# A change to a kernel

A Trainium2 kernel in raw Bass. Each change is traced through the code before it is run; then its result is given, and at the end why.

## The inputs

From the reference program:

~~~python
D_MODEL = 1024
BATCH = 1
SEQ = 256
DEPTH = 2
D_MIX = D_MODEL
D_GROUP = D_MIX // 4
HEAD_DIM = 64
RET_HEADS = D_GROUP // HEAD_DIM
ML_HEADS = D_GROUP // HEAD_DIM
CHUNK = 128
S5_CH = 16
S5_GROUPS = D_GROUP // S5_CH
S5_STATE = 64
HY_ORDER = 2
HY_EMB = 33
HY_BANDS = (HY_EMB - 1) // 2
HY_FFN = 64
HY_FAST_DECAY = 0.3
HY_SLOW_DECAY = 1.5
HY_TARGET = 1e-2
SHORT_CONV = 3
D_FF = 2816
N_EXPERTS = 8
TOP_K = 2
D_FF_EXPERT = 3584
ROPE_BASE = 10000.0
EPS = 1e-5
DN_ALPHA = (2 * DEPTH) ** 0.25
DN_BETA = (8 * DEPTH) ** -0.25
N_DENSE = (DEPTH + 1) // 2
N_MOE = DEPTH // 2
RET_COLS = 4 * D_GROUP
S5_COLS = D_GROUP
HY_COLS = (HY_ORDER + 1) * D_GROUP
ML_COLS = 4 * D_GROUP + 4 * ML_HEADS
D_IN = RET_COLS + S5_COLS + HY_COLS + ML_COLS
kernel_name = "hybrid_parallel_heads_encoder"
~~~

The reference program's inputs, by name, type and shape:

~~~text
x: float32 [1, 256, 1024]
ln_in_w: float32 [1024]
ln_in_b: float32 [1024]
w_in: float32 [2, 1024, 3088]
w_out: float32 [2, 1024, 1024]
ret_gn_w: float32 [2, 256]
s5_a_re: float32 [2, 2, 16, 64]
s5_a_im: float32 [2, 2, 16, 64]
s5_log_dt: float32 [2, 2, 16]
s5_b_re: float32 [2, 16, 64, 16]
s5_b_im: float32 [2, 16, 64, 16]
s5_c_re: float32 [2, 2, 16, 16, 64]
s5_c_im: float32 [2, 2, 16, 16, 64]
s5_d: float32 [2, 256]
s5_w_glu: float32 [2, 256, 256]
hy_conv_w: float32 [2, 3, 768]
hy_conv_b: float32 [2, 768]
hy_w1: float32 [2, 33, 64]
hy_b1: float32 [2, 64]
hy_w2: float32 [2, 64, 64]
hy_b2: float32 [2, 64]
hy_w3: float32 [2, 64, 1024]
hy_freq: float32 [2, 64]
hy_bias: float32 [2, 2, 256]
ml_conv_w: float32 [2, 3, 512]
ml_conv_b: float32 [2, 512]
ml_gate_b: float32 [2, 4, 4]
ml_gn_w: float32 [2, 256]
ln1_w: float32 [2, 1024]
ln1_b: float32 [2, 1024]
ln2_w: float32 [2, 1024]
ln2_b: float32 [2, 1024]
ffn_w1: float32 [1, 1024, 2816]
ffn_w3: float32 [1, 1024, 2816]
ffn_w2: float32 [1, 2816, 1024]
moe_router: float32 [1, 1024, 8]
moe_w1: float32 [1, 8, 1024, 3584]
moe_w3: float32 [1, 8, 1024, 3584]
moe_w2: float32 [1, 8, 3584, 1024]
~~~

## The kernel

This version passes the check below. Parts that the changes do not touch are left out, as marked.

~~~python
import math
from contextlib import ExitStack
import numpy as np
import concourse.bass as bass
from concourse import mybir
F32 = mybir.dt.float32
F32R = mybir.dt.float32r
I32 = mybir.dt.int32
ALU = mybir.AluOpType
ACT = mybir.ActivationFunctionType
AX = mybir.AxisListType
P = 128
D = 1024
L = 256
TT = L // P
KT = D // P
# ... lines 17 to 22 left out
D_FF = 2816
# ... lines 24 to 27 left out
FC = 256
NC_FF = D_FF // FC
NC_E = D_FFE // FC
SLOTS = 4
SLOT = 3 * KT * FC
MIX = KT * 512
CH = NE * NC_E
HS = KT // 2
UPW = 2 * KT * FC
# ... lines 37 to 39 left out
MOE_SLOTS = (2, 3, 0, 1)
UNITS = (0, 8, 9, 10, 11, 1, 2, 3, 12, 6, 7, 4, 5)
POS = {u: p for p, u in enumerate(UNITS)}
# ... lines 43 to 50 left out
MAGIC = 12582912.0
TURN = 6.2831850
INV2PI = 1.0 / (2.0 * math.pi)
# ... lines 54 to 65 left out
PAR, PAR_W = columns([
    ("s5_c", 2 * 16 * 32), ("s5_b", 512), ("glu", 512), ("hy_w3", 1024), ("hy_w12", 64), ("gate_w", KT * 16),
    ("router", KT * NE), ("gate_b", 16), ("a_re", 16), ("a_im", 16), ("log_dt", 16), ("conv", 10 * 4), ("hy_bias", 4),
    ("ret_gn", 2), ("ml_gn", 2), ("s5_d", 2), ("hy_b1", 1), ("hy_b2", 1), ("hy_freq", 1)])
def trunk(nc, x, ln, const, par, w_in, w_out, ffn, moe, tab, out):
    ctx = ExitStack()
    with ctx:
# ... lines 73 to 84 left out
        ring = [sb(f"ring{i}", [P, SLOT]) for i in range(SLOTS)]
        h = sb("h", [P, TT, D])
        lnb = sb("lnb", [P, 2 * D])
        cst = sb("cst", [P, CONST_W])
        pr = sb("pr", [P, PAR_W])
        hT = sb("hT", [P, KT, L])
# ... lines 91 to 94 left out
        yT = sb("yT", [P, KT, L])
        spec = sb("spec", [P, 2, TT, 512])
        sc = sb("sc", [P, 2048])
        small = sb("small", [P, 360])
        over = sb("over", [P, 8], I32)
        def over_sb(name, under, first, shape):
            return nc.alloc_sbuf_tensor_at(name, shape, F32R, offset=place_of[under] + 4 * first)
        xs = f"ring{SPLIT_SLOT}"
# ... lines 103 to 108 stand in the diff
        assert UPW <= CONST["rot_c"][0] and 2 * KT * P <= PAR["gate_w"][0]
        ex_up_hi = over_sb("ex_up_hi", "cst", 0, [P, KT, 2 * FC])
        assert all(place_of[f"ring{i}"] == place_of["ring0"] + 4 * i * SLOT for i in range(SLOTS))
        win = [nc.alloc_sbuf_tensor_at(f"win{i}", [P, MIX], F32, offset=place_of["ring0"] + 4 * i * MIX)
               for i in range(3)]
        ring_lo = [over_sb(f"ring_lo{i}", f"ring{i}", 0, [P, SLOT]) for i in range(SLOTS)]
        ex_x = [[over_sb(f"ex_x{i}_{n}", a, q * KT * P, [P, KT, P]) for q, n in enumerate(("hi", "lo"))]
                for i, a in enumerate(("cv", "pr", "lnb"))]
        assert 3 * D <= PAR["gate_w"][0]
        y_hi, y_lo = over_sb("y_hi", "yT", 0, [P, D]), over_sb("y_lo", "pr", 2 * D, [P, D])
        assert CONST["pick"][0] == CONST["pos"][0] + 2 * L and H * P == 512
        h_hi = [over_sb("h_hi0", "yT", D, [P, D]), over_sb("h_hi1", "cst", CONST["pos"][0], [P, D])]
        h_lo = over_sb("h_lo", "h", 0, [P, TT, D])
        pick_x = over_sb("pick_x", "sc", 1024, [P, TT, 2 * P])
        place = [over_sb(f"place{i}", "sc", 1536 + i * 256, [P, L]) for i in range(2)]
# ... lines 124 to 127 left out
        def W(name, rows=P):
            a, b = PAR[name]
            return pr[0:rows, a:b]
# ... lines 131 to 138 left out
        conv_w = W("conv").rearrange("p (t j) -> p t j", j=4)
# ... lines 140 to 152 left out
        yTf = yT[:, :, :].rearrange("p k n -> p (k n)")
        hy_t = [yTf[:, i * 512:(i + 1) * 512] for i in range(4)]
        g4 = ring[3][0:H, 0:1024].rearrange("p (k n) -> p k n", k=4)
        lf = ring[3][0:H, 1024:1536].rearrange("p (k n) -> p k n", k=2)
        ex = ring[3][0:H, 1536:2048].rearrange("p (k n) -> p k n", k=2)
        acum = ring[3][0:H, 2048:2560].rearrange("p (k n) -> p k n", k=2)
        brow = ring[3][0:H, 2560:3072].rearrange("p (k n) -> p k n", k=2)
        crow = ring[3][0:H, 3072:3584].rearrange("p (k n) -> p k n", k=2)
        nmrow = ring[3][0:H, 3584:4096].rearrange("p (k n) -> p k n", k=2)
# ... lines 162 to 164 left out
        def s5_table(i):
            src = ring[3][:, i * 1024:(i + 1) * 1024] if i < 6 else ring[2][:, (i - 2) * 1024:(i - 1) * 1024]
            return src.rearrange("p (s d n) -> p s d n", s=2, d=2)
        s5_work = [ring[2][:, q * 1024:(q + 1) * 1024].rearrange("p (s d n) -> p s d n", s=2, d=2) for q in range(4)]
        s5z = ring[2][:, 512:1024].rearrange("p (t n) -> p t n", t=2)
        s5s = ring[2][:, 1024:1536].rearrange("p (t n) -> p t n", t=2)
# ... lines 171 to 184 left out
        s5c = W("s5_c").rearrange("p (r j c) -> p r j c", r=2, c=32)
        s5b = W("s5_b").rearrange("p (t r m) -> p t r m", t=2, r=2)
# ... lines 187 to 195 left out
        s5v = [sm(168 + 16 * i, 16) for i in range(11)]
# ... lines 197 to 209 left out
        LAST = ((0, 0), (1, 0), (0, 1), (1, 1))
        LAST_BANK = (6, 7, 4, 5)
        s_id, s_cst, s_par, s_ln = sem("identity_in"), sem("const_in"), sem("params_in"), sem("ln_in")
        s_x = [sem(f"x_in{t}") for t in range(TT)]
        s_pos = sem("positions_in")
# ... lines 215 to 228 left out
        c_dt, c_th, c_exp, c_cos = sem("s5_dt"), sem("s5_theta"), sem("s5_abs"), sem("s5_abar")
        t_ph, t_tab = sem("tab_phase"), sem("tab_sin")
        t_st = [sem(f"tab_stored{i}") for i in range(2)]
# ... lines 232 to 251 left out
        d_x, d_uh, d_ul, d_up, d_sil, d_pr, d_mh, d_mid, d_wh, d_dn = (
# ... lines 253 to 273 left out
        def ff_use(i):
            return FF_SLOTS[i % 3], 16 * (i // 3 + 1)
# ... lines 276 to 279 left out
        def bank_evacuated(eng, l, p):
# ... lines 281 to 283 left out
            elif u < 6:
                eng.wait_ge(cv_ev, 5 * l + (1, 2, 3, 4, 5)[u - 1])
            elif u < 8:
                eng.wait_ge(rot_ev, 2 * l + u - 5)
            elif u < 10:
                eng.wait_ge(vg_ev, 2 * l + u - 7)
            elif u < 12:
# ... lines 291 to 297 stand in the diff
        @block.sync
        def _(sp):
            def load_ff(i):
                s, _ = ff_use(i)
                if i >= 3:
                    sp.wait_ge(freed, i - 2)
                sp.dma_start(ring[s][:, :], ffn[i]).then_inc(loaded[s], 16)
# ... lines 305 to 311 left out
            def load_up(c, chunk):
                s = MOE_SLOTS[c % SLOTS]
                sp.dma_start(ring[s][:, 0:UPW], chunk[:, 0:UPW]).then_inc(up_in[s], 16)
            def load_w2(c, chunk):
                s = MOE_SLOTS[c % SLOTS]
                sp.dma_start(ring[s][:, UPW:SLOT], chunk[:, UPW:SLOT]).then_inc(w2_in[s], 16)
# ... lines 318 to 320 left out
            def load_ln(n):
# ... lines 322 to 324 left out
                elif n == 4:
                    sp.wait_ge(e_uu, 2 * NC_E * 6)
                elif n:
# ... lines 328 to 335 left out
            sp.dma_start(pr[:, :], par[0]).then_inc(s_par, 16)
# ... lines 337 to 350 left out
            sp.dma_start(pr[:, :], par[1]).then_inc(s_par, 16)
            sp.wait_ge(mix_ready, 2)
            load_ff(2)
            for i in range(3, NC_FF):
# ... lines 355 to 358 left out
            for q in range(2):
                sp.wait_ge(t_st[q], 16 * 4)
            sp.wait_ge(freed, 10)
            sp.dma_start(ring[2][:, 4096:SLOT].rearrange("p (i m) -> p i m", i=2),
                         tab[1, 6:8].rearrange("i p m -> p i m")).then_inc(s_tab[1], 16)
            sp.wait_ge(freed, 11)
            sp.dma_start(ring[3][:, :].rearrange("p (i m) -> p i m", i=6),
                         tab[1, 0:6].rearrange("i p m -> p i m")).then_inc(s_tab[0], 16)
            sp.wait_ge(d_dn, 2 * NC_FF)
# ... lines 368 to 413 left out
        def _(po):
            nc.gpsimd.memset(mhalf, -0.5).then_inc(init, 1)
            po.wait_ge(init, 1)
            for n in range(NLN):
                if n in (1, 3):
# ... lines 419 to 424 left out
                    for i in range(8):
                        po.wait_ge(b_x, 2 * (8 * l + i + 1))
                        T = s5_table(i)
# ... lines 428 to 437 left out
        def _(pe):
# ... lines 439 to 458 left out
            def pre(l, k):
                fx, fsq, pm, pb = fx_[l], fsq_[l], pm_[l], pre_bank[l]
                if k == 0:
                    pe.wait_ge(s_par, 16 * (l + 1))
                    pe.wait_ge(s_pos, 16)
                    mm(pb[0][0:64, 0:L], w1_feat, z_feat, start=True, stop=True).then_inc(f_mm, 1)
                elif k == 1:
                    pe.wait_ge(f_sin, 2 * l + 1)
                    mm(pb[1][0:64, 0:L], W("hy_w12", 64), fx[3], start=True, stop=True).then_inc(f_mm, 1)
                elif k < 6:
                    j = k - 2
                    if j == 0:
                        pe.wait_ge(f_sin, 2 * l + 2)
                        pe.wait_ge(f_red, 2 * l + 2)
                    if j >= 2:
                        pe.wait_ge(f_win, 4 * l + j - 1)
                    mm(pb[j % 2][:, :], fx[3][:, (j // 2) * P:(j // 2 + 1) * P],
                       W("hy_w3", 64)[:, (j % 2) * 512:(j % 2 + 1) * 512], start=True, stop=True).then_inc(f_raw, 1)
                elif k == 6:
                    pe.wait_ge(f_win, 4 * l + 4)
                    for t in range(TT):
                        pe.wait_ge(f_sq, 2 * l + t + 1)
                        for d in range(2):
                            ins = mm(pb[0][:, :], K("ones"), fsq[t][:, :, d, :], start=(t == 0 and d == 0),
                                     stop=(t == 1 and d == 1))
                    ins.then_inc(f_sum, 1)
                elif k < 11:
                    j = k - 7
                    pe.wait_ge(s_cst, 16)
                    pe.wait_ge(f_pm, l + 1)
                    pe.wait_ge(f_sqrt, l + 1)
                    if l == 0 and j >= 2:
                        pe.wait_ge(f_spec, j - 1)
                    s, ft = j // 2, j % 2
                    for t in range(TT):
                        ins = mm((bank[SPEC_BANK[j]] if l else pb[(j + 1) % 2])[:, :], dft[s][:, t, ft * P:(ft + 1) * P],
                                 pm[:, s, t].rearrange("p o c -> p (o c)"), start=(t == 0), stop=(t == 1))
                    ins.then_inc(f_spm, 1)
# ... lines 497 to 646 left out
            def s5_in(l, i):
                if i == 0:
                    pe.wait_ge(s_par, 16 * (l + 1))
# ... lines 650 to 678 left out
            def out_product(l, group, b):
# ... lines 680 to 685 left out
                t, hf = b // 2, b % 2
# ... lines 687 to 866 left out
            def dense():
                NU = 2 * NC_FF
                def up(u):
                    for w in range(2):
                        pe.wait_ge(d_ul, 2 * u + w + 1)
                        for k in range(KT):
                            for n, (i, j) in enumerate(SPLIT):
                                ins = mm(bank[4 + u % 2][:, w * L:(w + 1) * L], ff_up[j][:, w, k, :],
                                         ff_x[i][:, k, :], start=(k == 0 and n == 0), stop=(k == KT - 1 and n == 2))
# ... lines 876 to 886 stand in the diff
                    ins.then_inc(d_dn, 1)
                pe.wait_ge(d_x, 4)
                for u in range(NU):
# ... lines 890 to 896 stand in the diff
                    pre(1, k)
            pe.wait_ge(s_id, 16)
            keep_busy(10, 7)
            transposes_of_h(0)
# ... lines 901 to 908 left out
            rw = W("router").rearrange("p (k n) -> p k n", k=KT)
            for i, t in enumerate(TILES[3]):
                if i:
                    keep_busy(4, 4)
                for k in range(KT):
                    if k % HS == 0:
                        pe.wait_ge(ht_ready, 12 + 2 * i + k // HS + 1)
                    ins = mm(bank[6][:, t * NE:(t + 1) * NE], hT[:, k, t * P:(t + 1) * P], rw[:, k, :],
                             start=(k == 0), stop=(k == KT - 1))
# ... lines 918 to 927 left out
            def gather(m, q):
                if q == 0:
                    pe.wait_ge(e_p, m + 1)
                elif q >= 2:
                    pe.wait_ge(e_xg, 4 * m + q - 1)
                for i in range(2):
                    k = 2 * q + i
                    for t in range(TT):
                        for n, part in enumerate((h_hi[t], h_lo[:, t, :])):
# ... lines 937 to 947 left out
            def scatter(x, q0):
# ... lines 949 to 952 left out
                for q in (q0, q0 + 1):
                    if q >= 2:
                        pe.wait_ge(e_acc, x * 4 + (q - 1))
                    for n, part in enumerate((y_hi, y_lo)):
# ... lines 957 to 959 left out
            def scatter_last(x):
                pe.wait_ge(e_t, x + 1)
                pe.wait_ge(e_acc, 4 * x)
                for (t, hf), b in zip(LAST, LAST_BANK):
                    pe.wait_ge(e_yl, x * 2 + hf + 1)
                    for n, part in enumerate((y_hi, y_lo)):
                        ins = mm(bank[b][:, :], place[x % 2][:, t * P:(t + 1) * P], part[:, hf * 512:(hf + 1) * 512],
                                 start=(n == 0), stop=(n == 1))
                    ins.then_inc(e_sc, 1)
            def up(g, carried):
                x, c = g // NC_E, g % NC_E
                b = bank[4 + g % 2]
                lo = ring_lo[MOE_SLOTS[g % SLOTS]][:, 0:UPW].rearrange("p (k n) -> p k n", k=KT)
                for q in range(2):
                    pe.wait_ge(e_ul, 2 * g + (q + 1))
                    for k in range(HS * q, HS * (q + 1)):
# ... lines 976 to 981 left out
                        for m, (x_, w_) in enumerate(SPLIT):
                            ins = mm(b[:, :], ex_x[x % 3][x_][:, k, :], (ex_up_hi, lo)[w_][:, k, :],
                                     start=(k == 0 and m == 0), stop=(k == KT - 1 and m == 2))
# ... lines 985 to 990 left out
            def down(g):
# ... lines 992 to 998 left out
                lo = ring_lo[MOE_SLOTS[g % SLOTS]]
                for hf in range(2):
                    for f in range(2):
                        if last and f and hf == 0:
                            pe.wait_ge(e_wl, g + 1)
                        i = f * D + hf * 512
                        w2 = (ex_w2_hi[g % 2][:, i:i + 512], lo[:, UPW + i:UPW + i + 512])
                        for m, (a, b) in enumerate(SPLIT):
                            ins = mm(bank[2 * (x % 2) + hf][:, :], ex_mid[a][:, g % 2, f * P:(f + 1) * P], w2[b],
                                     start=(c == 0 and f == 0 and m == 0),
                                     stop=(c == NC_E - 1 and f == 1 and m == 2))
                    if last and hf == 0:
                        ins.then_inc(e_dh, 1)
                    if g % CH == CH - 2 and hf == 0:
# ... lines 1013 to 1015 left out
            def all_experts(b):
# ... lines 1017 to 1020 left out
                for i in range(CH):
# ... lines 1022 to 1033 left out
                    elif x < x0 + NE - 1:
# ... lines 1035 to 1048 left out
        def _(ac):
            act = nc.scalar.activation
            def keep_h(t):
                act(h_hi[t][:, :], h[:, t, :], ACT.Copy).then_inc(q_hi, 1)
                act(acc[:, t, :], h[:, t, :], ACT.Copy, scale=ALPHA).then_inc(q_res, 1)
            def evacuate_h(n):
                dst = ff_x[0] if n == 1 else hT
                for i, t in enumerate(TILES[n]):
                    if n == 3 and i:
                        keep_h(TILES[3][0])
                    for j in range(2):
                        ac.wait_ge(ht_ps, 4 * n + 2 * i + j + 1)
# ... lines 1061 to 1066 stand in the diff
                    ac.wait_ge(f_red, 2 * l + k + 1)
                    act(fx[3], fx[2], ACT.Sin).then_inc(f_sin, 1)
                elif k in (3, 5):
                    t = (k - 3) // 2
                    ac.wait_ge(f_win, 4 * l + 2 * t + 2)
                    act(fsq[t], filt[:, t], ACT.Square).then_inc(f_sq, 1)
                elif k == 6:
# ... lines 1074 to 1083 stand in the diff
                    ac.wait_ge(s_pos, 16)
                    act(s5v[7], s5v[5], ACT.Sin, scale=-TURN, bias=K("halfpi")).then_inc(c_exp, 1)
                elif 13 <= k < 21:
                    i = k - 13
                    v = 8 * l + i
                    tfr = tfr_[l][i % 2]
                    ac.wait_ge(t_ph, v + 1)
                    if l == 0:
                        b = s5_table(i).rearrange("p s d n -> p s (d n)")
                    else:
                        b = tst[:, i % 2]
                        if i >= 2:
                            ac.wait_ge(t_st[i % 2], 16 * (i // 2))
                    act(b[:, 1], tfr, ACT.Sin, scale=TURN).then_inc(t_tab, 1)
                    act(b[:, 0], tfr, ACT.Abs).then_inc(t_tab, 1)
                    ac.wait_ge(t_tab, 3 * v + 2)
                    act(b[:, 0], b[:, 0], ACT.Sin, scale=-TURN, bias=K("halfpi")).then_inc(t_tab, 1)
                    if l:
                        ac.wait_ge(t_tab, 3 * v + 3)
                        ac.dma_start(tab[l, i].rearrange("p (s n) -> p s n", s=2), b).then_inc(t_st[i % 2], 16)
            def take_unit(l, i):
                b = bank[UNIT_BANK[POS[i]]]
                ac.wait_ge(pj, 13 * l + POS[i] + 1)
                if i == 0:
                    act(uT[:, :, :], b[:, :].rearrange("p (t n) -> p t n", t=2), ACT.Copy).then_inc(u_ev, 1)
                elif i < 6:
# ... lines 1110 to 1113 left out
                elif i < 10:
                    t = i - 8
                    act(vg[:, t, 0:256], b[:, 0:256], ACT.Copy)
                    act(vg[:, t, 256:512], b[:, 256:512], ACT.Silu).then_inc(vg_ev, 1)
                else:
                    t = i - 10
                    act(v65[:, t, :, 0:HD], b[:, 0:256].rearrange("p (a c) -> p a c", a=H), ACT.Copy)
# ... lines 1121 to 1125 left out
            def hyena(l, n):
                u = 2 * l + n
                ac.wait_ge(z_tr, u + 1)
                act(sc[:, 0:512], bank[0][:, :], ACT.Copy).then_inc(z_tm, 1)
            def head_out(m, b, gn, k0):
                ac.wait_ge(n_tr, m + 1)
                ac.wait_ge(z_iv, 2 * (m // 2) + 2)
                for c in range(2):
                    ins = act(yT[:, k0 + c, :], bank[b][:, c * L:(c + 1) * L], ACT.Copy, scale=gn[:, c:c + 1])
                ins.then_inc(n_ev, 1)
            def ret_qk(l):
                for half in range(2):
                    ac.wait_ge(r_tr, 2 * l + half + 1)
                    act(qkT[:, 2 * half:2 * half + 2, :], bank[4 + half][:, :].rearrange("p (q n) -> p q n", q=2),
                        ACT.Copy).then_inc(r_qk, 1)
            def ml_gates(l, j):
                ac.wait_ge(m_gt, 2 * l + j + 1)
                ac.wait_ge(b_y, 8 * l + 2)
                act(g4[:, 2 * j:2 * j + 2, :], bank[4][0:H, :].rearrange("p (k n) -> p k n", k=2),
                    ACT.Copy).then_inc(m_g4, 1)
            def ml_log(l):
                ac.wait_ge(m_abs, l + 1)
                act(ex, ex, ACT.Exp, scale=-1.0).then_inc(m_exp, 1)
                ac.wait_ge(m_exp, l + 1)
                act(ex, ex, ACT.Ln, bias=1.0).then_inc(m_ln, 1)
            def ml_floor(l):
                ac.wait_ge(m_cols, l + 1)
                act(emm, colsb[:, 16:32], ACT.Exp).then_inc(m_em, 1)
            def ml_exps(l, a):
# ... lines 1155 to 1158 left out
                for d in range(2):
                    m, n = (0, 1) if d == 0 else (1, 0)
                    col = (d * 2 + m) * H + a
                    act(w[:, 3 * d + 2], c[:, d * L + n * P:d * L + (n + 1) * P], ACT.Exp, scale=-1.0,
                        bias=colsb[:, col:col + 1]).then_inc(m_w, 1)
                    for t in range(TT):
                        col = (d * 2 + t) * H + a
                        act(w[:, 3 * d + t], wmask[:, a % 2, d, t, :], ACT.Exp,
                            bias=colsb[:, col:col + 1]).then_inc(m_w, 1)
            def s5_gelu(l):
                ac.wait_ge(b_v, l + 1)
                act(s5z, s5z, ACT.Gelu_apprx_tanh).then_inc(b_g, 1)
            def s5_gate(l):
# ... lines 1172 to 1177 stand in the diff
                pre(0, 14)
                pre(0, 15)
                take_unit(0, 8)
                pre(0, 16)
# ... lines 1182 to 1208 left out
                head_out(0, 4, W("ret_gn"), 0)
# ... lines 1210 to 1214 left out
                head_out(1, 4, W("ml_gn"), 6)
            def mix_1():
# ... lines 1217 to 1236 left out
                head_out(2, 4, W("ret_gn"), 0)
# ... lines 1238 to 1242 left out
                head_out(3, 4, W("ml_gn"), 6)
            def split_up(q, s):
                wt = ring[s][:, 0:UPW].rearrange("p (k n) -> p k n", k=KT)
                act(ex_up_hi[:, HS * q:HS * (q + 1), :], wt[:, HS * q:HS * (q + 1), :], ACT.Copy).then_inc(e_uh, 1)
            def ff_up_hi(u, w):
                s, v = ff_use(u // 2)
                if w == 0 and u % 2 == 0:
# ... lines 1250 to 1255 stand in the diff
                    mix_0()
                else:
                    mix_1()
                if l == 1:
# ... lines 1260 to 1263 left out
                if l == 0:
                    ac.wait_ge(mix_ready, 2)
                    act(alpha_id, ident, ACT.Copy, scale=ALPHA).then_inc(d_id, 1)
                    for w in range(2):
                        ff_up_hi(0, w)
                evacuate_h(2 * l + 1)
                if l == 0:
                    for u in range(2 * NC_FF):
# ... lines 1272 to 1278 stand in the diff
                        if u < 2 * NC_FF - 1:
                            ff_up_hi(u + 1, 1)
                        ac.wait_ge(d_pr, u + 1)
# ... lines 1282 to 1289 stand in the diff
            act(rt[2], rt[2], ACT.Exp).then_inc(q_ex, 1)
            def take_x(m, q):
                ac.wait_ge(e_g, 4 * m + (q + 1))
                for i in range(2):
                    ins = act(ex_x[(2 * m + i) % 3][0][:, 2 * q:2 * q + 2, :],
                              bank[6 + q % 2][:, :].rearrange("p (k e s) -> p k e s", k=2, e=2)[:, :, i, :], ACT.Copy)
                ins.then_inc(e_xh, 1)
            def take_y(x):
                for q in range(2):
# ... lines 1299 to 1302 left out
                    act(y_hi[:, q * 512:(q + 1) * 512], bank[2 * (x % 2) + q][:, :], ACT.Copy).then_inc(e_y, 1)
            def mid_hi(g):
                ac.wait_ge(e_mt, g + 1)
                act(ex_mid[0][:, g % 2, :], bank[4 + g % 2][:, 0:L], ACT.Copy).then_inc(e_mh, 1)
            def all_experts(b):
# ... lines 1308 to 1316 left out
                for i in range(CH):
# ... lines 1318 to 1329 left out
                    if not more:
                        ac.wait_ge(w2_in[here], 16 * (g // SLOTS + 1))
                        ac.wait_ge(e_dn, g + 1)
                        for f, done_ in enumerate((e_lh, e_wh)):
                            act(ex_w2_hi[g % 2][:, f * D:(f + 1) * D], ring[here][:, UPW + f * D:UPW + (f + 1) * D],
                                ACT.Copy).then_inc(done_, 1)
# ... lines 1336 to 1342 left out
                    act(ex_w2_hi[g % 2][:, :], ring[here][:, UPW:SLOT], ACT.Copy).then_inc(e_wh, 1)
# ... lines 1344 to 1355 left out
        def _(ve):
            tt, ts, stt = nc.vector.tensor_tensor, nc.vector.tensor_scalar, nc.vector.scalar_tensor_tensor
            count = [0]
            def link(ins):
                count[0] += 1
                ins.then_inc(dch, 1)
                ve.wait_ge(dch, count[0])
            def layer_norm(n, src, ready):
                def stats(t):
# ... lines 1365 to 1368 left out
                    ts(var[:, t:t + 1], mv[:, t, 1:2], EPS, None, ALU.add).then_inc(ln_var, 1)
                def centre(t):
                    for c in range(2):
                        part = slice(c * 512, (c + 1) * 512)
                        ins = stt(out=h[:, t, part], in0=src(t, c), scalar=mv[:, t, 0:1], in1=ln_home(n)[:, part],
                                  op0=ALU.subtract, op1=ALU.mult)
                    link(ins)
                def scale(i, t):
                    ve.wait_ge(ln_rstd, 2 * n + i + 1)
                    stt(out=h[:, t, :], in0=h[:, t, :], scalar=rstd[:, t:t + 1], in1=ln_home(n)[:, D:2 * D],
# ... lines 1379 to 1399 left out
            def dense_done(i, t):
                if i == 0:
                    ve.wait_ge(d_half, 1)
                else:
                    ve.wait_ge(d_dn, 2 * NC_FF)
# ... lines 1405 to 1410 stand in the diff
                    ve.wait_ge(f_mm, 2 * l + k + 1)
                    b = W("hy_b1" if k == 0 else "hy_b2", 64)
                    link(ts(fx[0], pb[k][0:64, 0:L], b, W("hy_freq", 64), ALU.add, ALU.mult))
                    link(ts(fx[1], fx[0], INV2PI, MAGIC, ALU.mult, ALU.add))
                    link(ts(fx[1], fx[1], MAGIC, None, ALU.subtract))
# ... lines 1416 to 1418 left out
                    ts(fx[2], fx[2], 3.1415925, -3.1415925, ALU.min, ALU.max).then_inc(f_red, 1)
                elif k < 6:
# ... lines 1421 to 1428 left out
                elif k == 6:
                    ve.wait_ge(f_win, 4 * l + 4)
                    for t in range(TT):
                        for s, m in enumerate(("m0", "nm0")):
                            ins = stt(out=pm[:, s, t], in0=filt[:, t, :, 1, :], scalar=K(m)[:, t:t + 1],
                                      in1=filt[:, t, :, 0, :], op0=ALU.mult, op1=ALU.add)
                    ins.then_inc(f_pm, 1)
                elif k < 11:
                    j = k - 7
                    ve.wait_ge(f_spm, 4 * l + j + 1)
# ... lines 1439 to 1451 stand in the diff
                    link(ts(n1, n1, 1.0, None, ALU.subtract))
                    tt(sn, n1, W("a_re"), ALU.mult)
                    tt(cs, n2, W("a_im"), ALU.mult)
                    tt(dt_, n2, W("a_re"), ALU.mult)
                    tt(th, n1, W("a_im"), ALU.mult)
                    tt(n3, W("a_re"), W("a_re"), ALU.mult)
                    link(tt(x1, W("a_im"), W("a_im"), ALU.mult))
                    tt(n1, sn, cs, ALU.add)
                    tt(n2, dt_, th, ALU.subtract)
                    link(tt(n3, n3, x1, ALU.add))
# ... lines 1462 to 1464 left out
                elif k == 12:
                    n1, n2 = s5v[8], s5v[9]
# ... lines 1467 to 1472 left out
                    tt(cr, ct_[0], ct_[1], ALU.subtract)
                    link(stt(out=ci, in0=ct_[2], scalar=-1.0, in1=ct_[3], op0=ALU.mult, op1=ALU.subtract))
                elif k < 21:
                    i = k - 13
                    v = 8 * l + i
                    tf = s5v[3]
# ... lines 1479 to 1482 left out
                    elif l == 0:
                        ve.wait_ge(s_pos, 16)
                    for d in range(2):
                        ins = ts(ph[:, d * L:(d + 1) * L], pos[:, d * L:(d + 1) * L], tf[:, 2 * i + d:2 * i + d + 1],
                                 None, ALU.mult)
                    link(ins)
                    link(ts(kk, ph, MAGIC, MAGIC, ALU.add, ALU.subtract))
# ... lines 1490 to 1493 left out
                    tt(tfr, ph, kk, ALU.subtract).then_inc(t_ph, 1)
# ... lines 1495 to 1522 left out
            def gates(l):
                ve.wait_ge(pj, 13 * l + POS[12] + 1)
                tt(gts, bank[UNIT_BANK[POS[12]]][:, 0:32].rearrange("p (t g) -> p t g", t=2), bc(W("gate_b"), 1, TT),
                   ALU.add).then_inc(gate_ev, 1)
            def hyena_product(l, n):
                u = 2 * l + n
                ve.wait_ge(z_sp, u + 1)
                if n == 0:
                    ve.wait_ge(f_spec, 4 * l + 4)
                    if l:
                        for q in range(2):
                            ve.wait_ge(t_st[q], 16 * 4)
# ... lines 1535 to 1541 left out
                tt(t4[0], t4[0], t4[1], ALU.subtract)
                tt(t4[2], t4[2], t4[3], ALU.add).then_inc(z_pr, 1)
            def hyena_gate(l, n):
                ve.wait_ge(z_iv, 2 * l + n + 1)
                for c in range(2):
                    ins = stt(out=cv[:, c, :], in0=cv[:, c, :], scalar=W("hy_bias")[:, 2 * n + c:2 * n + c + 1],
                              in1=bank[0][:, c * L:(c + 1) * L], op0=ALU.mult, op1=ALU.add)
                link(ins)
                dst = cv[:, 0:2, :] if n == 0 else yT[:, 4:6, :]
                tt(dst, cv[:, 0:2, :], cv[:, 2 + 2 * n:4 + 2 * n, :], ALU.mult).then_inc(z_out, 1)
            def head_norm(m, o):
# ... lines 1553 to 1558 left out
                ts(hvar, hvar, 1.0 / HD, EPS, ALU.mult, ALU.add).then_inc(n_var, 1)
# ... lines 1560 to 1582 left out
            def ml_rows_b(l):
# ... lines 1584 to 1586 left out
                link(tt(lf, lf, ex, ALU.subtract))
# ... lines 1588 to 1590 left out
                link(tt(brow, i_, acum, ALU.subtract))
                scan(crow[:, 0, :], onerow, brow[:, 0, :], 0.0, ALU.mult, ALU.max)
                link(scan(crow[:, 1, ::-1], onerow, brow[:, 1, ::-1], 0.0, ALU.mult, ALU.max))
                stt(out=nmrow, in0=acum, scalar=-1.0, in1=crow, op0=ALU.mult, op1=ALU.subtract).then_inc(m_rows, 1)
# ... lines 1595 to 1637 left out
            def s5_tile_products(l, i):
                v = 8 * l + i
                T = s5_table(i)
# ... lines 1641 to 1645 left out
                elif i in (0, 6):
# ... lines 1647 to 1650 left out
            def s5_tile_scan(l, i):
                rr = s5v[4]
                scan = nc.vector.tensor_tensor_scan
                v = 8 * l + i
                T = s5_table(i)
                p1, p2 = s5_work[0:2]
                x1, x2 = T, s5_work[2 + i % 2]
                ve.wait_ge(b_p, v + 1)
                tt(p1[:, 0], p1[:, 0], p2[:, 1], ALU.add)
                link(tt(p2[:, 0], p2[:, 0], p1[:, 1], ALU.subtract))
# ... lines 1661 to 1673 left out
                tt(x1, T, bc(p1[:, 1], 1, 2), ALU.mult).then_inc(b_x, 1)
                ve.wait_ge(b_x, 2 * (v + 1))
            def s5_skip(l):
                ve.wait_ge(b_y, 8 * (l + 1))
                for c in range(2):
                    ins = stt(out=s5z[:, c, :], in0=uT[:, c, :], scalar=W("s5_d")[:, c:c + 1],
                              in1=bank[7][:, c * L:(c + 1) * L], op0=ALU.mult, op1=ALU.add)
                ins.then_inc(b_v, 1)
            def s5_end(l):
                ve.wait_ge(b_sig, l + 1)
# ... lines 1684 to 1689 stand in the diff
                pre(0, 14)
                pre(0, 15)
                pre(0, 16)
                s5_tile_products(0, 0)
# ... lines 1694 to 1807 left out
            def up_lo(g, q, s):
                ve.wait_ge(e_uh, g * 2 + (q + 1))
                half = slice(q * UPW // 2, (q + 1) * UPW // 2)
                hi = ex_up_hi[:, HS * q:HS * (q + 1), :].rearrange("p k n -> p (k n)")
                tt(ring_lo[s][:, half], ring[s][:, half], hi.bitcast(F32), ALU.subtract).then_inc(e_ul, 1)
            def ff_up_lo(u, w):
                ve.wait_ge(d_uh, 2 * u + w + 1)
# ... lines 1815 to 1820 stand in the diff
                if l == 0:
                    mix_0()
                else:
                    mix_1()
                layer_norm(2 * l + 1, of(h), mixed(l))
                if l == 0:
                    ff_up_lo(0, 0)
                    for i, t in enumerate(TILES[1]):
                        for j in range(2):
                            ve.wait_ge(ht_ready, 4 + 2 * i + j + 1)
                            k, c = 4 * j, t * P
                            tt(ff_x[1][:, k:k + 4, c:c + P],
                               bank[HT_BANK[1] + 2 * t + j][:, :].rearrange("p (q n) -> p q n", q=4),
                               ff_x[0][:, k:k + 4, c:c + P].bitcast(F32), ALU.subtract).then_inc(d_x, 1)
                    ff_up_lo(0, 1)
# ... lines 1836 to 1841 stand in the diff
                            ff_up_lo(u + 1, 1)
# ... lines 1843 to 1857 stand in the diff
                        pre(1, k)
            lg, sel, el = rt[0], rt[1], rt[2]
            def keep_h_lo(i, t):
                ve.wait_ge(q_res, i + 1)
                ve.wait_ge(q_hi, i + 1)
                tt(h_lo[:, t, :], h[:, t, :], h_hi[t][:, :].bitcast(F32), ALU.subtract).then_inc(q_lo, 1)
# ... lines 1864 to 1873 left out
            ts(sel, rt[3], 1.5, None, ALU.is_lt).then_inc(q_sel, 1)
            ve.wait_ge(q_sel, 1)
            ts(rt[4], sel, -4096.0, 4096.0, ALU.mult, ALU.add)
            link(nc.vector.tensor_reduce(rt1[:, 0:2], lg, AX.X, ALU.max))
            tt(el, lg, bc(rt1[:, 0:2], 2, NE), ALU.subtract).then_inc(q_l, 1)
# ... lines 1879 to 1882 left out
            def gates_and_total():
# ... lines 1884 to 1890 left out
                ts(over[:, 0:1], rt1[:, 6:7], P + 0.5, None, ALU.is_gt).then_inc(q_px, 1)
# ... lines 1892 to 1905 left out
            def x_lo(m, q):
                ve.wait_ge(e_xh, 4 * m + (q + 1))
                for i in range(2):
                    x_ = ex_x[(2 * m + i) % 3]
                    k = slice(2 * q, 2 * q + 2)
                    ins = tt(x_[1][:, k, :], bank[6 + q % 2][:, :].rearrange("p (k e s) -> p k e s", k=2, e=2)[:, :, i, :],
                             x_[0][:, k, :].bitcast(F32), ALU.subtract)
                ins.then_inc(e_xg, 1)
            def take_y_lo(x):
                for q in range(2):
                    ve.wait_ge(e_y, x * 2 + (q + 1))
                    tt(y_lo[:, q * 512:(q + 1) * 512], bank[2 * (x % 2) + q][:, :],
                       y_hi[:, q * 512:(q + 1) * 512].bitcast(F32), ALU.subtract).then_inc(e_yl, 1)
            def mid_lo(g):
                ve.wait_ge(e_mh, g + 1)
                tt(ex_mid[1][:, g % 2, :], bank[4 + g % 2][:, 0:L], ex_mid[0][:, g % 2, :].bitcast(F32),
                   ALU.subtract).then_inc(e_mid, 1)
            def w2_lo(g):
                s = MOE_SLOTS[g % SLOTS]
                ve.wait_ge(e_wh, g + 1)
                tt(ring_lo[s][:, UPW:SLOT], ring[s][:, UPW:SLOT], ex_w2_hi[g % 2][:, :].bitcast(F32),
                   ALU.subtract).then_inc(e_wl, 1)
            def w2_lo_half(g, f):
# ... lines 1929 to 1933 left out
                part = slice(UPW + f * D, UPW + (f + 1) * D)
                tt(ring_lo[s][:, part], ring[s][:, part], ex_w2_hi[g % 2][:, f * D:(f + 1) * D].bitcast(F32),
                   ALU.subtract).then_inc((e_ll, e_wl)[f], 1)
            def add_last(x, n):
                t, hf = LAST[n]
                ve.wait_ge(e_sc, x * 4 + n + 1)
                part = acc[:, t, hf * 512:(hf + 1) * 512]
                stt(out=part, in0=bank[LAST_BANK[n]][:, :], scalar=comb[:, t, x % NE:x % NE + 1], in1=part,
                    op0=ALU.mult, op1=ALU.add).then_inc(e_acc, 1)
            def last_norm(b):
                x = b * NE + NE - 1
                def stats(t):
# ... lines 1946 to 1949 left out
                    ts(var[:, t:t + 1], mv[:, t, 1:2], EPS, None, ALU.add).then_inc(ln_var, 1)
                def centre(t):
                    for c in range(2):
                        part = slice(c * 512, (c + 1) * 512)
                        ins = stt(out=o[:, t, part], in0=acc[:, t, part], scalar=mv[:, t, 0:1], in1=lnb[:, part],
                                  op0=ALU.subtract, op1=ALU.mult)
# ... lines 1956 to 2031 left out
            with ve.If(crowded[0] == 1):
                ts(posx, posx, float(P), None, ALU.subtract).then_inc(q_px, 1)
# ... lines 2034 to 2127 left out
        .transpose(1, 0, 2).reshape(P, MIX) for w in WIN_LOADS]) for l in range(DEPTH)])
# ... lines 2129 to 2146 left out
~~~

## The check

Each version is built for the chip and then run in the instruction-level simulator with its race detector on. The run must end, and the outputs must be finite and agree with the reference within bounds. A version can fail by a data race, a semaphore race, a deadlock, NaN or inf, wrong values, a read of memory that it has not written, or a refusal by the build. The simulator fills memory that was never written with NaN and refuses most reads of bytes that still belong to an earlier tile. The race detector takes semaphore waits and drains, with what follows from them, as order. Queue order serves between TensorE's matmuls and transposes, except in the row-tile case below; on another engine it does not order a compute instruction's write after an earlier compute instruction's read, whatever the distance. It also counts as data races, when nothing orders them, two engines on one PSUM bank and 32-partition quadrant, reads included; two matmuls from different row tiles of one tiling mode into one bank and quadrant; and two Pool instructions in which different Q7 cores both read or both write the same 16 partitions, the cores being counted from each operand's start partition. A wait on an engine's compute instruction covers its earlier compute instructions. Most reads of SBUF or PSUM bytes last written under another tensor's name are refused, padding included.

## Change 1, to the kernel above

~~~diff
--- before.py
+++ after.py
@@ -103,6 +103,7 @@
         ff_x = [over_sb("ff_x_hi", "hT", 0, [P, KT, L]), over_sb("ff_x_lo", xs, 0, [P, KT, L])]
         ff_up = [over_sb(f"ff_up_{n}", xs, (1 + i) * KT * L, [P, 2, KT, P]) for i, n in enumerate(("hi", "lo"))]
         ff_w2 = [over_sb(f"ff_w2_{n}", "lnb", i * D, [P, D]) for i, n in enumerate(("hi", "lo"))]
+        ff_w2_end = [over_sb(f"ff_w2_end_{n}", "yT", i * D, [P, D]) for i, n in enumerate(("hi", "lo"))]
         ff_mid = [over_sb(f"ff_mid_{n}", "sc", 1024 + i * 512, [P, 2, L]) for i, n in enumerate(("hi", "lo"))]
         ex_w2_hi = [over_sb(f"ex_w2_hi{i}", a, 0, [P, 2 * D]) for i, a in enumerate(("spec", "hT"))]
         ex_mid = [over_sb("ex_mid_hi", "cv", 2048, [P, 2, L]), over_sb("ex_mid_lo", "uT", 0, [P, 2, L])]
@@ -291,7 +292,7 @@
                 eng.wait_ge(vo_ev, 2 * l + u - 9)
             else:
                 eng.wait_ge(gate_ev, l + 1)
-        PRE1 = tuple(range(11, 21)) + tuple(range(7))
+        PRE1 = {u: k for u, k in enumerate(tuple(range(11, 21)) + tuple(range(7)), start=2)}
         SPEC_BANK = (5, 6, 4, 7)
         NLN = 5
         block = ctx.enter_context(nc.Block())
@@ -876,11 +877,12 @@
                         ins.then_inc(d_up, 1)
                 def down(u):
                     pe.wait_ge(d_mid, 2 * u + 2)
+                    w2 = ff_w2 if u < NU - 1 else ff_w2_end
                     for t in range(TT):
                         for hf in range(2):
                             for n, (i, j) in enumerate(SPLIT):
                                 ins = mm(bank[2 * t + hf][:, :], ff_mid[i][:, u % 2, t * P:(t + 1) * P],
-                                         ff_w2[j][:, hf * 512:(hf + 1) * 512], start=False,
+                                         w2[j][:, hf * 512:(hf + 1) * 512], start=False,
                                          stop=(u == NU - 1 and n == 2))
                         if u == NU - 1 and t == 0:
                             ins.then_inc(d_half, 1)
@@ -890,7 +892,7 @@
                     up(u)
                     if u:
                         down(u - 1)
-                    if u < len(PRE1):
+                    if u in PRE1:
                         pre(1, PRE1[u])
                 down(NU - 1)
                 for k in range(7, 11):
@@ -1061,6 +1063,12 @@
                         act(dst[:, 4 * j:4 * j + 4, t * P:(t + 1) * P],
                             bank[HT_BANK[n] + 2 * t + j][:, :].rearrange("p (q n) -> p q n", q=4), ACT.Copy
                             ).then_inc(ht_ready, 1)
+            def s5_step(l):
+                ac.wait_ge(s_par, 16 * (l + 1))
+                act(s5v[0], W("log_dt"), ACT.Exp).then_inc(c_dt, 1)
+            def s5_radius(l):
+                ac.wait_ge(c_th, l + 1)
+                act(s5v[4], s5v[1], ACT.Exp).then_inc(c_exp, 1)
             def pre(l, k):
                 fx, fsq, filt, rnorm = fx_[l], fsq_[l], filt_[l], rnorm_[l]
                 if k in (0, 1):
@@ -1074,10 +1082,6 @@
                     ac.wait_ge(f_sum, l + 1)
                     act(rnorm, pre_bank[l][0][:, :], ACT.Sqrt).then_inc(f_sqrt, 1)
                 elif k == 11:
-                    ac.wait_ge(s_par, 16 * (l + 1))
-                    act(s5v[0], W("log_dt"), ACT.Exp).then_inc(c_dt, 1)
-                    ac.wait_ge(c_th, l + 1)
-                    act(s5v[4], s5v[1], ACT.Exp).then_inc(c_exp, 1)
                     act(s5v[5], s5v[3], ACT.Abs).then_inc(ach, 1)
                     act(s5v[6], s5v[3], ACT.Sin, scale=TURN).then_inc(c_exp, 1)
                     ac.wait_ge(ach, l + 1)
@@ -1172,6 +1176,8 @@
                 ac.wait_ge(b_glu, l + 1)
                 act(s5s, bank[7][:, :].rearrange("p (t n) -> p t n", t=2), ACT.Sigmoid).then_inc(b_sig, 1)
             def mix_0():
+                s5_step(0)
+                s5_radius(0)
                 pre(0, 11)
                 take_unit(0, 0)
                 pre(0, 13)
@@ -1250,6 +1256,9 @@
                     ac.wait_ge(loaded[s], v)
                 wt = ring[s][:, 0:2 * KT * FC].rearrange("p (k w n) -> p k w n", k=KT, w=2)
                 act(ff_up[0][:, w], wt[:, :, w, (u % 2) * P:(u % 2 + 1) * P], ACT.Copy).then_inc(d_uh, 1)
+            def ff_w2_hi(u, dst):
+                w2 = ring[ff_use(u // 2)[0]][:, 2 * KT * FC + (u % 2) * D:][:, 0:D]
+                act(dst[0][:, :], w2, ACT.Copy).then_inc(d_wh, 1)
             evacuate_h(0)
             for l in range(DEPTH):
                 if l == 0:
@@ -1272,7 +1281,11 @@
                         if u < 2 * NC_FF - 1:
                             ac.wait_ge(d_up, 2 * u + 1)
                             ff_up_hi(u + 1, 0)
-                        if 0 < u <= len(PRE1):
+                        if u == 1:
+                            s5_step(1)
+                        if PRE1.get(u) == 11:
+                            pre(1, 11)
+                        elif PRE1.get(u - 1, 11) != 11:
                             pre(1, PRE1[u - 1])
                         ac.wait_ge(d_up, 2 * u + 2)
                         act(sil[u % 2], bank[4 + u % 2][:, 0:L], ACT.Silu).then_inc(d_sil, 1)
@@ -1282,8 +1295,14 @@
                         act(ff_mid[0][:, u % 2, :], mid, ACT.Copy).then_inc(d_mh, 1)
                         if u:
                             ac.wait_ge(d_dn, u)
-                        w2 = ring[ff_use(u // 2)[0]][:, 2 * KT * FC + (u % 2) * D:][:, 0:D]
-                        act(ff_w2[0][:, :], w2, ACT.Copy).then_inc(d_wh, 1)
+                        if u < 2 * NC_FF - 1:
+                            ff_w2_hi(u, ff_w2)
+                        if u == 2 * NC_FF - 2:
+                            for q in range(2):
+                                ac.wait_ge(t_st[q], 16 * 4)
+                            ff_w2_hi(u + 1, ff_w2_end)
+                        if u == 1:
+                            s5_radius(1)
                     evacuate_h(2)
             keep_h(TILES[3][1])
             ac.wait_ge(q_l, 1)
@@ -1405,6 +1424,15 @@
             def pre_norm(l):
                 ve.wait_ge(f_sqrt, l + 1)
                 link(nc.vector.reciprocal(rnorm_[l], rnorm_[l]))
+            def s5_angle(l):
+                dt_, x1, th, tf = s5v[0:4]
+                ve.wait_ge(s_par, 16 * (l + 1))
+                ve.wait_ge(c_dt, l + 1)
+                tt(x1, W("a_re"), dt_, ALU.mult)
+                link(tt(th, W("a_im"), dt_, ALU.mult))
+                link(ts(th, th, INV2PI, None, ALU.mult))
+                link(ts(tf, th, MAGIC, MAGIC, ALU.add, ALU.subtract))
+                tt(tf, th, tf, ALU.subtract).then_inc(c_th, 1)
             def pre(l, k):
                 fx, filt, pm, rnorm, pb = fx_[l], filt_[l], pm_[l], rnorm_[l], pre_bank[l]
                 if k in (0, 1):
@@ -1439,13 +1467,6 @@
                     tt(spec[:, j // 2, j % 2, :], (bank[SPEC_BANK[j]] if l else pb[(j + 1) % 2])[:, :], rnorm, ALU.mult).then_inc(f_spec, 1)
                 elif k == 11:
                     dt_, x1, th, tf, rr, _, sn, cs, n1, n2, n3 = s5v
-                    ve.wait_ge(s_par, 16 * (l + 1))
-                    ve.wait_ge(c_dt, l + 1)
-                    tt(x1, W("a_re"), dt_, ALU.mult)
-                    link(tt(th, W("a_im"), dt_, ALU.mult))
-                    link(ts(th, th, INV2PI, None, ALU.mult))
-                    link(ts(tf, th, MAGIC, MAGIC, ALU.add, ALU.subtract))
-                    tt(tf, th, tf, ALU.subtract).then_inc(c_th, 1)
                     ve.wait_ge(c_exp, 3 * l + 3)
                     tt(n1, rr, cs, ALU.mult)
                     link(tt(n2, rr, sn, ALU.mult))
@@ -1684,6 +1705,7 @@
                 ve.wait_ge(z_iv, 2 * l + 2)
                 tt(yT[:, 2:4, :], s5z, s5s, ALU.mult).then_inc(b_out, 1)
             def mix_0():
+                s5_angle(0)
                 pre(0, 11)
                 pre(0, 12)
                 pre(0, 13)
@@ -1815,6 +1837,10 @@
                 wt = ring[ff_use(u // 2)[0]][:, 0:2 * KT * FC].rearrange("p (k w n) -> p k w n", k=KT, w=2)
                 tt(ff_up[1][:, w], wt[:, :, w, (u % 2) * P:(u % 2 + 1) * P], ff_up[0][:, w].bitcast(F32),
                    ALU.subtract).then_inc(d_ul, 1)
+            def ff_w2_lo(u, dst):
+                ve.wait_ge(d_wh, u + 1)
+                w2 = ring[ff_use(u // 2)[0]][:, 2 * KT * FC + (u % 2) * D:][:, 0:D]
+                tt(dst[1][:, :], w2, dst[0][:, :].bitcast(F32), ALU.subtract).then_inc(d_mid, 1)
             layer_norm(0, of(h), lambda i, t: ve.wait_ge(s_x[t], 16))
             for l in range(DEPTH):
                 ve.wait_ge(ht_ready, 8 * l + 4)
@@ -1836,6 +1862,8 @@
                     for u in range(2 * NC_FF):
                         if u < 2 * NC_FF - 1:
                             ff_up_lo(u + 1, 0)
+                        if u == 1:
+                            s5_angle(1)
                         ve.wait_ge(d_sil, u + 1)
                         tt(mid, sil[u % 2], bank[4 + u % 2][:, L:2 * L], ALU.mult).then_inc(d_pr, 1)
                         if u < 2 * NC_FF - 1:
@@ -1843,15 +1871,16 @@
                         ve.wait_ge(d_mh, u + 1)
                         tt(ff_mid[1][:, u % 2, :], mid, ff_mid[0][:, u % 2, :].bitcast(F32), ALU.subtract
                            ).then_inc(d_mid, 1)
-                        ve.wait_ge(d_wh, u + 1)
-                        w2 = ring[ff_use(u // 2)[0]][:, 2 * KT * FC + (u % 2) * D:][:, 0:D]
-                        tt(ff_w2[1][:, :], w2, ff_w2[0][:, :].bitcast(F32), ALU.subtract).then_inc(d_mid, 1)
+                        if u < 2 * NC_FF - 1:
+                            ff_w2_lo(u, ff_w2)
                         ve.wait_ge(d_mid, 2 * u + 2)
+                        if u == 2 * NC_FF - 2:
+                            ff_w2_lo(u + 1, ff_w2_end)
                         if u % 2:
                             ve.sem_inc(freed, 1)
-                        if u < len(PRE1):
+                        if u in PRE1:
                             pre(1, PRE1[u])
-                        elif u == len(PRE1) + 1:
+                        elif u == max(PRE1) + 2:
                             pre_norm(1)
                     layer_norm(2, lambda t, c: bank[2 * t + c][:, :], dense_done)
                     for k in range(7, 11):
~~~

### Trace

**Step 1, inventory in diff order.**
- `ff_w2_end`: two F32R tensors [P, D] over `yT` at floats 0 and 1024. `yT` holds KT*L = 2048 floats, so they cover it exactly.
- `PRE1`: now a dict, u=2→11, 3→12, ..., 11→20, 12→0, ..., 18→6.
- PE `down(u)`: reads `ff_w2_end` for u = NU-1 = 21, `ff_w2` otherwise; `pre` is gated by `u in PRE1`.
- ACT: `s5_step` (s_par, c_dt) and `s5_radius` (c_th, c_exp) leave `pre` k=11; `mix_0` calls both.
- ACT `ff_w2_hi`: writes a chosen dst, increments d_wh. The dense loop calls step(1) at u=1, radius(1) at the end of u=1, and `pre(1, 11)` at u=2; the last w2 split moves to u=20 behind t_st.
- DVE: `s5_angle` leaves k=11; called in `mix_0` and at u=1. `ff_w2_lo` splits w2 for u=21 at u=20. `pre_norm` moves to u = 20.

**Step 2, extent and trips of PRE1.** NC_FF = 2816/256 = 11, so u runs 0..21. The dict has 10+7 = 17 entries and its maximum is 18; `u == max(PRE1) + 2` gives 20, which the loop reaches. Is every stage issued once on ACT? At u=0 and u=1, `PRE1.get(u - 1, 11)` gives 11 and nothing runs. At u=2 the first branch runs 11. At u=3, get(3)=12 and get(2)=11, so nothing. At u=4 stage 12 runs, which has no ACT branch in the printed lines. At u=5 stage 13 runs, at u=12 stage 20, at u=13 stage 0, at u=19 stage 6. At u=20 the default 11 skips. Each stage runs once.

**Step 3, S5 chain for layer 0.** ACT runs `s5_step(0)`, `s5_radius(0)`, `pre(0, 11)`; DVE runs `s5_angle(0)`, `pre(0, 11)`. The instruction sequences equal the removed ones, with their waits `s_par`, `c_dt`, `c_th` moved along. c_exp gets one from radius and two from k=11, so `c_exp >= 3` holds at the same place.

**Step 4, S5 chain for layer 1: can it deadlock?** ACT at u=1 waits d_up 3, issues `ff_up_hi(2, 0)`, then `s5_step(1)` waits s_par 32 and raises c_dt to 2. DVE at u=1 runs `ff_up_lo(2, 0)` then waits c_dt 2; neither ACT instruction needs this DVE step. ACT then goes through Silu, d_pr 2 and d_dn 1, and `s5_radius(1)` waits c_th 2, raised by DVE earlier in the same trip. At u=2 ACT issues k=11, c_exp reaches 6, and DVE at the end of u=2 waits 6. No cycle forms. The DMA of `par[1]` is issued before SP's wait `mix_ready, 2`, as before.

**Step 5, same-engine hazards in the S5 chain.** After the split, does k=11 overwrite `th` or `dt_` while `s5_angle` still reads them? `dt_` is last read by the linked `tt(th, W("a_im"), dt_, ...)`. `th` is last read by the final `tt(tf, th, tf, ...)`, which has no DVE wait of its own. Its c_th is waited by radius on ACT, whose c_exp precedes the count of 6 that DVE waits for. So the write in k=11 is ordered. `x1` is read by ACT's Exp, covered by the same c_exp. ACT's Abs and Sin of `s5v[3]` at u=2 follow c_th 2 on the same queue.

**Step 6, d_wh and d_mid counts.** For u ≤ 19 nothing differs: d_wh = u+1, d_mid = 2u+2. ACT at u=20 raises d_wh to 21 and then 22; at u=21 it raises none. DVE at u=20: mid lo → 41, `ff_w2_lo(20)` waits d_wh 21 → 42, `ve.wait_ge(d_mid, 42)`, then `ff_w2_lo(21)` waits d_wh 22 → 43. At u=21 mid lo → 44, and the wait for 44 passes. PE `down(20)` waits 42, which needs its own two products; `down(21)` waits 44, covering the split at 43. All d_mid increments come from DVE in order, so no wait can be met by a wrong one.

**Step 7, ring bytes for the early split.** Units 20 and 21 both lie in chunk 10. ACT waited `loaded` for that chunk in `ff_up_hi(20, 0)` during u=19, so reading half u%2=1 at u=20 finds it loaded. The slot is released by `sem_inc(freed, 1)` at u=21, after the d_mid 44 wait, so after the DVE read, which itself followed ACT's read through d_wh. SP's overwrite behind `freed, 11` is later than both.

**Step 8, `ff_w2` and `ff_mid` reuse.** At u=20 ACT waits `d_dn, 20` before writing `ff_w2`, so down(19) is done. At u=21 nothing writes `ff_w2`, so down(20) reads it undisturbed. `ff_mid` slot 1 at u=21 needs down(19), covered by the d_dn 20 wait of the preceding trip.

**Step 9, who holds yT at u=20?** The code gives `hy_t` over `yT`, and `hyena_product(1, 0)` waits `t_st` at 64 before writing `hy_t`; that points to the table staging `tst` lying in `yT`. Its definition is left out. Eight stores over two buffers give 4 × 16 = 64 each. ACT issues the last store at u=12, and `ac.wait_ge(t_st[q], 16 * 4)` stands before `ff_w2_hi(u + 1, ff_w2_end)`. The store waited t_tab for ACT's own writes, so those are ordered too. DVE's low half follows through d_wh 22. Layer 0's PE reads of `yT` precede the staging.

**Step 10, could `filt_[1]` or `pm_[1]` also be in yT?** `pm` must live until `pre(1, 7..10)` after the loop. Their homes are in left-out lines. `tst` appears to need all 2048 floats; a filter placed there afterwards cannot be excluded, but no printed line shows one. This remains the open point.

**Step 11, after the loop.** `y_hi`, `h_hi[0]`, `hy_t` and `yT` writes come after `dense_done`, whose last wait is `d_dn, 22`, the increment of `down(21)`. Names agree: `ff_w2_end` is written and read under its own names, fully, before down(21).

**Step 12, filter stages shifted by two.** PE k=6 at u=18 waits f_sq from ACT's k=5, run early in u=18 and needing f_win from DVE u=17. f_sqrt comes from ACT at u=19 and DVE's `pre_norm` waits it at u=20. The relative offsets are the old ones (16, 17, 18). No wait points backward.

**Step 13, operands.** ACT copies SBUF float32 to F32R in SBUF; DVE subtracts SBUF inputs into SBUF; PE takes F32R [P, 512] as moving operand. All are forms used for `ff_w2`.

**Step 14, weighing.** No printed line leads to a failure. The riskiest new access is the ACT write of `ff_w2_end[0]` over `yT` at u=20, closed against the staging stores by the `t_st` 64 wait. The residual risk is a hidden layer-1 buffer in `yT`, which would show as wrong values or a race. The forecast is a pass.

Verdict before the run: it passes the check (chance of passing: 82 in 100).

### Result

The version passed the check. It also gave the right result on a Trainium2 chip.

## Why change 1 passed

A near version failed with a data race:

~~~text
RaceCondition: Single-core race (core 0)
READ(small) without proper synchronization with prior op WRITE(small) which is Activation instruction #127, but this READ is only synchronized with Activation instructions through #122.
Prior Instruction I-14263 : ACT Activation out=[dt.float32@small_set+248:[[360, 128], [1, 16]]] in=[dt.float32@small_set+216:[[360, 128], [1, 16]], 0, 1, 0] func=ActivationFunctionType.Abs  update:S[act_chain]++1
[cut]
~~~

From that version to this one:

~~~diff
--- before.py
+++ after.py
@@ -1286,5 +1286,5 @@
                         if PRE1.get(u) == 11:
                             pre(1, 11)
-                        elif u - 1 in PRE1:
+                        elif PRE1.get(u - 1, 11) != 11:
                             pre(1, PRE1[u - 1])
                         ac.wait_ge(d_up, 2 * u + 2)
~~~

The easiest place to break is stage 11 on ACT. It runs at u=2 through `if PRE1.get(u) == 11`, while the other stages run one trip late. At u=3 `PRE1.get(u - 1, 11)` is 11, so `!= 11` keeps the late branch from issuing stage 11 again. At u=0, 1, 20 and 21 the default 11 also skips it.

The near version's `u - 1 in PRE1` is true at u=3, since 2 is a key, so `pre(1, 11)` runs twice. The message's prior write is an `Abs` from small+216 to small+248 that increments act_chain. With `s5v` starting at 168 in steps of 16, that is `act(s5v[5], s5v[3], ACT.Abs)`.

`ac.wait_ge(ach, l + 1)` asks for 2. Layer 0's Abs and the first layer-1 Abs already supply 2, so the repeated Abs, the third, is not waited for. The racing read is likely the following Sin of `s5v[5]` into `s5v[7]`; the message does not name it beyond READ(small).

The check and message decide: only a wait that needs the write, or a drain, orders the read. The PSUM page likewise says engine updates fire on completion, so an earlier increment proves nothing about a later write. The near version on a chip: not run.

The trace in hindsight. Step 2 decided it: it ran the dict through both ACT branches and showed each stage issued once, u=3 idle. It did not add that a repeat would outrun the absolute count in `ac.wait_ge(ach, l + 1)`, which is what the near version shows.



Steps 9 and 10 rested on left-out lines: the home of `tst`, and where the layer-1 filter buffers lie. The pass settles that no harmful overlap in `yT` shows up in this check; it does not show those homes.

To carry over. When one stage of a shifted schedule moves to an earlier trip, evaluate every branch at the trips beside it and confirm that the stage is issued once: a repeat makes waits on absolute semaphore counts pass early.
